# A change to a kernel

A Trainium2 kernel in Tile. Each change is traced through the code before it is run; then its result is given, and at the end why.

## The inputs

From the reference program:

~~~python
D_MODEL = 1024
BATCH = 1
SEQ = 256
DEPTH = 2
CHUNK = 64
EPS = 1e-6
POOL_WINDOWS = (2, 4, 8, 16)
POOL_GROUP = D_MODEL // 4
POOL_WIDTH = 4 * POOL_GROUP
SGU_LEN = 128
SGU_HEAD_DIM = 128
SGU_WIDTH = D_MODEL
SGU_HEADS = SGU_WIDTH // SGU_HEAD_DIM
GLA_HEADS = 4
GLA_KW = D_MODEL // 2
GLA_VW = D_MODEL
GLA_DK = GLA_KW // GLA_HEADS
GLA_DV = GLA_VW // GLA_HEADS
GLA_RANK = 16
GLA_TAU = 16.0
SB_HEAD_DIM = 128
SB_WIDTH = D_MODEL
SB_HEADS = SB_WIDTH // SB_HEAD_DIM
SB_QBLOCK = 128
EVEN_SIZES = (POOL_WIDTH, SGU_WIDTH, SGU_WIDTH, POOL_WIDTH + SGU_WIDTH)
ODD_SIZES = (GLA_KW, GLA_KW, GLA_VW, GLA_RANK, SB_WIDTH, SB_WIDTH, SB_WIDTH, GLA_VW + SB_WIDTH)
EVEN_IN = sum(EVEN_SIZES)
ODD_IN = sum(ODD_SIZES)
EVEN_MIX = POOL_WIDTH + SGU_WIDTH
ODD_MIX = GLA_VW + SB_WIDTH
N_EVEN = (DEPTH + 1) // 2
N_ODD = DEPTH // 2
DEPTH_2 = 1
MIX_WIDTH = D_MODEL
D_CONV = MIX_WIDTH // 2
D_SSM = MIX_WIDTH - D_CONV
CONV_HEAD_DIM = 64
CONV_HEADS = D_CONV // CONV_HEAD_DIM
def setup_inputs(seed=0):
    out = dict(first_inputs(seed))
    for name, value in second_inputs(seed + 1).items():
        if name != "x":
            out[name + "_2"] = value
    return out
def setup_inputs(seed=0):
    import zlib
    import numpy as np
    out = dict(_drawn_inputs(seed))
    spreads = {}
    factors = {'pool_scale': 4.191,
     'sgu_norm_g': 8.0,
     'sgu_b': 3.499,
     'gla_gate_b': 8.0,
     'gla_norm_g': 8.0,
     'ffn1_norm_2': 7.069,
     'lambda_re_2': 64.0,
     'lambda_im_2': 22.832,
     'log_dt_2': 26.8,
     'ssm_b_re_2': 32.608,
     'ssm_b_im_2': 33.008,
     'ssm_c_re_2': 34.808,
     'ssm_c_im_2': 32.248,
     'glu_b_2': 28.426,
     'out_norm_conv_2': 27.477,
     'out_norm_ssm_2': 24.925,
     'ffn2_norm_2': 8.0}
    for name, (base, spread) in spreads.items():
        noise = np.random.default_rng([zlib.crc32(name.encode()), seed]).standard_normal(out[name].shape)
        drawn = base * np.exp(spread * noise) if base else spread * noise
        out[name] = __import__('jax').numpy.asarray(drawn.astype(out[name].dtype))
    for name, factor in factors.items():
        out[name] = (out[name] * factor).astype(out[name].dtype)
    return out
~~~

## The kernel

This version passes the check below. Parts that the changes do not touch are left out, as marked.

~~~python
import math
from collections import deque
from contextlib import ExitStack
from itertools import chain
import numpy as np
import concourse.bass as bass
import concourse.tile as tile
from concourse import mybir
from concourse._compat import with_exitstack
F32 = mybir.dt.float32
F32R = mybir.dt.float32r
U32 = mybir.dt.uint32
# ... lines 13 to 16 left out
D = 1024
T = 256
# ... lines 19 to 24 left out
for _n, _w in (
    ("c", 8), ("cond", 8),
    ("ada0_sc", 8), ("ada0_sh", 8), ("g0", 8),
# ... lines 28 to 34 left out
    ("sg", 1), ("nsg", 1), ("one", 1), ("mhalf", 2),
# ... lines 36 to 50 left out
def host_arrays(i):
# ... lines 52 to 54 left out
    a["x"] = i["x"].reshape(2, 128, D)
    w = i["even_in_w"][0]
    a["we"] = _units_in(np.concatenate([w[:, 2048:3072], w[:, 0:2048], w[:, 3072:]], 1))
# ... lines 58 to 60 left out
    s = w[:, 2064:5136].reshape(D, 3, 2, 512)
# ... lines 62 to 66 left out
    for n in ("1", "2"):
        wg = i[f"ffn{n}_w_gate_2"][0].reshape(D, NFF, 1, 256)
        wu = i[f"ffn{n}_w_up_2"][0].reshape(D, NFF, 1, 256)
        a[f"wf{n}"] = _units_in(np.concatenate([wg, wu], 2).reshape(D, 2 * DFF))
# ... lines 71 to 75 left out
    ada = i["ada_w"].reshape(2, D, 3, D)
    wm = i["w_mod_2"][0].reshape(D, 9, D)
# ... lines 78 to 80 left out
    ab = i["ada_b"].reshape(2, 3, D)
    bm = i["b_mod_2"][0].reshape(9, D)
    two = lambda v: np.concatenate([v.T, v.T], 0)
    val = {
        "c": _col(i["c"][0]), "cond": _col(i["cond_2"][0]),
        "ada0_sc": _col(ab[0, 1]), "ada0_sh": _col(ab[0, 0]), "g0": _col(i["norm_g"][0]),
# ... lines 87 to 100 left out
        "one": np.ones((128, 1), f), "mhalf": np.full((128, 2), -0.5, f),
    }
    a["cols"] = np.ascontiguousarray(np.concatenate([val[n].astype(f, copy=False) for n in COLS], 1))
    a["rows"] = np.stack([
        i["sgu_b"][0].reshape(D), i["final_g"], i["final_norm_2"]])
# ... lines 106 to 113 left out
    cst = [np.eye(128), np.ones((128, 128)), r[:, None] > r[None, :], sw, r[:, None] < r[None, :],
           (r[:, None] <= r[None, :]) & (r[:, None] // 64 == r[None, :] // 64),
           np.tile(np.arange(T) % 64 != 0, (128, 1))]
    a["cst"] = np.ascontiguousarray(np.concatenate([np.asarray(m, f) for m in cst], 1))
    t = np.arange(T)
    pt = np.zeros((4, T, T), f)
    for g, wd in enumerate(WINDOWS):
# ... lines 121 to 128 left out
def build(ctx, tc, I, out, dbg=None):
# ... lines 130 to 145 left out
    V, A, P, PE = nc.vector, nc.scalar, nc.gpsimd, nc.tensor
    ctx.enter_context(tc.manual_schedule())
    big = lambda shape, name: bigp.tile(shape, F32, tag="big", name=name)
    t2 = lambda shape, name: tp.tile(shape, F32, tag="t2", name=name)
    aux = lambda shape, name: paux.tile(shape, F32, tag="aux", name=name)
    bank = lambda shape, name: pacc.tile(shape, F32, tag="acc", name=name)
# ... lines 152 to 154 left out
    nc.sync.dma_start(cols, I["cols"])
    col = lambda n, j=None, w=1: (
        cols[:, COLS[n][0]:COLS[n][0] + COLS[n][1]] if j is None else cols[:, COLS[n][0] + j:COLS[n][0] + j + w])
    x = [xp.tile([128, D], F32, name=f"x{t}") for t in range(2)]
    cst = cp.tile([128, 6 * 128 + T], F32, name="cst")
    ident, ones, tri, swap, strict, glam = (cst[:, 128 * j:128 * j + 128] for j in range(6))
    cstart = cst[:, 768:768 + T]
# ... lines 162 to 164 left out
    c1, c2 = sil[:, 0:8], sil[:, 8:16]
    def row(n):
        r = bcp.tile([128, D], F32, tag="bc", name=f"row_{n}", bufs=1)
        j = ROWS.index(n)
        nc.sync.dma_start(r, I["rows"][j:j + 1, :].to_broadcast([128, D]))
# ... lines 170 to 189 left out
    after = clock.after
# ... lines 191 to 195 left out
    def silu(dst, src):
        A.activation(dst, src, AF.Silu)
        table[0] = None
    def split(dst_hi, dst_lo, src):
        A.activation(dst_hi, src, AF.Copy)
        V.tensor_tensor(dst_lo, src, dst_hi.bitcast(F32), ALU.subtract)
    class Stream:
# ... lines 203 to 206 left out
        def add(self, kind, src, use=None):
            self.items.append((kind, src, use))
        def load(self):
            while self.loaded < len(self.items) and len(self.raws) + self.held < self.RAW:
                src = self.items[self.loaded][1]
                raw = rawp.tile([128, 2048], F32, tag="raw", name="raw")
                if callable(src):
                    src(raw)
                else:
                    nc.sync.dma_start(raw, src)
                self.raws.append(raw)
                self.loaded += 1
        def one(self, defer=None):
            self.load()
            kind, _, use = self.items[self.at]
            self.at += 1
            raw = self.raws.popleft()
            if kind == "w":
                hi = hp.tile([128, 2048], F32R, tag="hi", name="hi")
                lo = hp.tile([128, 2048], F32R, tag="lo", name="lo")
                A.activation(hi, raw, AF.Copy)
                rest = lambda: V.tensor_tensor(lo, raw, hi.bitcast(F32), ALU.subtract)
                if defer is None:
                    rest()
                else:
                    defer.append(rest)
                    self.held += 1
                self.ready.append((hi, lo))
                self.live += 1
            elif kind == "f":
                self.ready.append(raw)
                self.held += 1
            else:
                use(raw)
            self.load()
        def tick(self, n, mods=True, defer=None):
            while n and self.at < len(self.items):
# ... lines 244 to 246 left out
                kind = self.items[self.at][0]
                if kind == "w" and self.live >= self.LIVE or kind == "f" and self.held >= self.RAW or (
                        kind == "m" and not mods):
                    return
                n -= kind != "f"
                self.one(defer)
        def take(self, n):
            while len(self.ready) < n:
                self.one()
            return [self.ready.popleft() for _ in range(n)]
# ... lines 257 to 261 left out
    S = Stream()
    def block(release=0, units=1, mods=True):
        S.done(release)
        clock.run()
        if mods:
            next(side[0], None)
        S.tick(units, mods)
        clock.n += 1
    side = [iter(())]
    mods, ssm = {}, {}
# ... lines 272 to 274 left out
            pending.popleft()()
    def mod(kind, b, cv, bias, name, g=None, half=False):
        st = {}
        def use(u):
            def run(raw):
                if u == 0:
                    settle(1)
                    st["acc"] = accp.tile([128, D], F32, tag="acc", name="macc")
                acc = st["acc"]
                for jj in range(2):
                    j = 2 * u + jj
                    src = raw[:, jj * D:(jj + 1) * D]
                    if j == 0:
                        A.activation(acc, src, AF.Copy, scale=cv[:, 0:1])
                    else:
                        V.scalar_tensor_tensor(acc, src, cv[:, j:j + 1], acc, ALU.mult, ALU.add)
                if u == 3:
                    pending.append(final)
                    after(4, lambda: settle(0 if pending and pending[0] is final else 1))
            return run
        def final():
            acc = st["acc"]
            if kind == "gate":
                G = bcp.tile([128, D], F32, tag="gate", name=f"G_{name}")
                for h in range(2):
                    c = slice(h * 512, h * 512 + 512)
                    ps = aux([128, 512], "pgate")
                    PE.matmul(ps, lhsT=ones, rhs=acc[:, c], start=True, stop=False)
                    for k in range(4):
                        PE.matmul(ps[:, k * 128:k * 128 + 128], lhsT=col(bias, 4 * h + k).to_broadcast([128, 128]),
                                  rhs=ident, start=False, stop=k == 3)
                    A.activation(G[:, c], ps, AF.Copy, scale=0.5 if half else 1.0)
                mods["G_" + name] = G
                return
            ps = aux([128, 8], "pcol")
            for k in range(8):
                PE.matmul(ps[:, k:k + 1], lhsT=acc[:, k * 128:(k + 1) * 128], rhs=ones[:, 0:1], start=True, stop=True)
            v = cp.tile([128, 8], F32, name=f"{kind}_{name}")
            mods[f"{kind}_{name}"] = v
            V.tensor_tensor(v, ps, col(bias), ALU.add)
            if kind == "S":
                V.scalar_tensor_tensor(v, v, 1.0, col(g), ALU.add, ALU.mult)
        return [("m", I["mod"][b, u], use(u)) for u in range(4)]
    def weave(ws, ms=(), *spans):
        at, k = [[] for _ in ws], 0
        for lo, hi, n in spans:
            for j in range(n):
                at[lo + (hi - lo) * j // n].append(ms[k])
                k += 1
        assert k == len(ms)
        for w, others in zip(ws, at):
            for it in others:
                S.add(*it)
            S.add(*w)
    def load_ssm(raw, n, h):
        nc.sync.dma_start(raw, ssm[n][h])
    W = lambda arr, us: [("w", arr[u], None) for u in us]
    chunk_units = lambda arr, cs: W(arr, [2 * c + h for c in cs for h in range(2)])
    first = {}
    def first_mod(kind, b, n):
# ... lines 335 to 367 stand in the diff
        ins, outs = ([chunk_units(w, [c + j]) for j in order] for w, c in ((win, c0), (wout, 0)))
        return ins[0] + ins[1] + outs[0] + ins[2] + outs[1] + ins[3] + outs[2] + outs[3]
    def ffn_order(wi, wd):
        o = chunk_units(wi, [0, 1])
        for c in range(2, NFF):
            o += chunk_units(wi, [c]) + W(wd, [c - 2])
        return o + W(wd, [NFF - 2, NFF - 1])
    weave([("f", I["poolw"][0], None)] + chunk_units(I["we"], range(EARLY, 6)) + gate_order(I["we"], 6, I["weo"], EG),
          mod("S", 3, c1, "ada1_sc", "o", g="g1") + mod("H", 4, c1, "ada1_sh", "o")
          + mod("gate", 2, c1, "ada0_g", "e") + mod("S", 6, c2, "m_sc1", "f1", g="n_f1"), (0, 16, 12), (16, 23, 4))
    weave(chunk_units(I["wo"], range(10)) + gate_order(I["wo"], 10, I["woo"], OG),
          mod("H", 7, c2, "m_sh1", "f1")
          + mod("gate", 5, c1, "ada1_g", "o") + mod("gate", 8, c2, "m_g1", "f1", half=True)
          + mod("S", 9, c2, "m_sc2", "m", g="n_mix") + mod("H", 10, c2, "m_sh2", "m"), (6, 30, 20))
    weave(ffn_order(I["wf1"], I["wd1"]), mod("gate", 11, c2, "m_g2", "m")
          + mod("S", 12, c2, "m_sc3", "f2", g="n_f2") + mod("H", 13, c2, "m_sh3", "f2"), (6, 27, 12))
    weave(chunk_units(I["wm"], range(3)))
    for n, then in (("dW", chunk_units(I["wm"], [3])), ("dV", [])):
        for h in range(2):
            S.add("f", lambda raw, n=n, h=h: load_ssm(raw, n, h))
        weave(then)
    weave(W(I["glu"], [0]) + W(I["wmo"], range(4)))
    weave(ffn_order(I["wf2"], I["wd2"]), mod("gate", 14, c2, "m_g3", "f2", half=True), (6, 27, 4))
    wg = cp.tile([128, 8, 16], F32, name="wglr")
    wgh, wgl = (cp.tile([128, 8, 16], F32R, name=n) for n in ("wglrh", "wglrl"))
    def rstd_of(ss):
        w, parts = ss.shape[1], ss.shape[2]
        ms = sp.tile([128, w], F32, tag="ms", name="ms")
        if parts == 2:
            P.tensor_scalar(ms, ss[:, :, 0], ss[:, 0, 1:2], EPS, ALU.add, ALU.add)
        else:
            P.tensor_scalar(ms, ss[:, :, 0], EPS, None, ALU.add)
        r = sp.tile([128, w], F32, tag="rstd", name="rstd")
        P.tensor_tensor(r, ms, cols[:, COLS["mhalf"][0]:COLS["mhalf"][0] + w], ALU.pow)
        return r
    def sumsq(src, ss, n=D):
        junk = tp.tile([128, D], F32, tag="xn", name="junk", bufs=1)
        A.activation(junk[:, 0:src.shape[-1]], src, AF.Square, scale=1.0 / math.isqrt(n), accum_out=ss)
    def new_ss(w=1, parts=1):
        return sp.tile([128, w, parts], F32, tag=f"ss{w}{parts}", name="ss")
    def norm_a(t, ss):
        r = rstd_of(ss)
        xn = tp.tile([128, D], F32, tag="xn", name="xn", bufs=1)
        V.tensor_scalar(xn, x[t], r, None, ALU.mult)
        return xn
    def norm_b(xn, alloc=None):
        ps = [(alloc or aux)([128, 4, 128], "pT") for _ in range(2)]
        for k in range(8):
            PE.transpose(ps[k // 4][:, k % 4, :], xn[:, k * 128:(k + 1) * 128], ident)
        return ps
    def norm_c(t, ps, name):
        Sc, H = mods["S_" + name], mods["H_" + name]
        hs = [t2([128, 4, 128], "hT") for _ in range(2)]
        for k in range(4):
            A.activation(hs[0][:, k, :], ps[0][:, k, :], AF.Identity, scale=Sc[:, k:k + 1], bias=H[:, k:k + 1])
            V.tensor_scalar(hs[1][:, k, :], ps[1][:, k, :], Sc[:, 4 + k:5 + k], H[:, 4 + k:5 + k], ALU.mult, ALU.add)
        for hf in range(2):
            split(xh[:, hf * 4:hf * 4 + 4, tslice(t)], xl[:, hf * 4:hf * 4 + 4, tslice(t)], hs[hf])
    def mm3(ps, ah, al, bh, bl, start, stop):
        PE.matmul(ps, lhsT=ah, rhs=bh, start=start, stop=False)
        PE.matmul(ps, lhsT=ah, rhs=bl, start=False, stop=False)
        PE.matmul(ps, lhsT=al, rhs=bh, start=False, stop=stop)
    def tok(us, t, wait=False, mid=None, mods=True, steps=None):
        ps = mmt([128, 512], "ptok")
        ks = [(k, us[k // 4], slice((k % 4) * 512, (k % 4) * 512 + 512)) for k in range(8)]
        if wait:
            for k, (hi, _), c in ks:
                PE.matmul(ps, lhsT=xh[:, k, tslice(t)], rhs=hi[:, c], start=k == 0, stop=False)
                PE.matmul(ps, lhsT=xl[:, k, tslice(t)], rhs=hi[:, c], start=False, stop=False)
            for k, (_, lo), c in ks:
                PE.matmul(ps, lhsT=xh[:, k, tslice(t)], rhs=lo[:, c], start=False, stop=k == 7)
        else:
            for k, (hi, lo), c in ks:
# ... lines 441 to 444 left out
                if k == 4 and mid is None and steps is None:
                    S.done(t)
                    S.tick(1, mods)
                mm3(ps, xh[:, k, tslice(t)], xl[:, k, tslice(t)], hi[:, c], lo[:, c], k == 0, k == 7)
        return ps
    class Chan:
        def __init__(self, us, q, wait=False):
            self.ps = mmt([128, 2, T], "pchan")
            self.todo = deque()
            for j in range(2):
                three = [[], [], []]
                for k in range(8):
# ... lines 457 to 459 left out
                    for n, (a, b) in enumerate(((hi[:, c], xh), (hi[:, c], xl), (lo[:, c], xh))):
# ... lines 461 to 465 left out
                self.todo += [(j, a, b, n == 0, n == 23) for n, (j, a, b) in enumerate(order)]
        def run(self, n=16):
            for _ in range(min(3 * n, len(self.todo))):
# ... lines 469 to 476 left out
    def first_two(post, mid=None):
# ... lines 478 to 483 left out
        for j in range(2):
            post(j, 1, tok(us[j], 1, mods=j == 1 or mid is None))
# ... lines 486 to 496 left out
    class Out:
        def __init__(self):
            self.acc = [[bank([128, 512], f"acc{t}{h}") for h in range(2)] for t in range(2)]
            self.started = [False, False]
        def unit(self, t, u, yh, yl, last=False):
            hi, lo = u
            for k in range(2):
                for h in range(2):
                    c = slice(k * D + h * 512, k * D + h * 512 + 512)
                    mm3(self.acc[t][h], yh[:, k, :], yl[:, k, :], hi[:, c], lo[:, c], not self.started[t] and k == 0,
                        last and k == 1)
            self.started[t] = True
        def finish(self, t, gate):
            ss = new_ss(1, 2)
            for h in range(2):
                c = slice(h * 512, h * 512 + 512)
                tmp = t2([128, 512], "otmp")
                V.tensor_tensor(tmp, self.acc[t][h], gate[:, c], ALU.mult)
# ... lines 515 to 517 left out
    def y_split(y, yh, yl):
        ps = aux([128, 2, 128], "pyT")
# ... lines 520 to 522 left out
    class Next:
        def __init__(self, name, pre=None):
            self.name, self.pre, self.ps = name, pre, None
        def a(self, t, ss):
            if self.pre is not None:
                ss = self.pre(t, ss)
            self.xn = norm_a(t, ss)
        def b(self, t):
            norm_c(t, norm_b(self.xn), self.name)
    def tail(op, parts, gname, nxt):
        settle()
        G = mods["G_" + gname]
# ... lines 535 to 537 left out
        for t in range(2):
            for j, (u, y) in enumerate(parts):
# ... lines 540 to 553 left out
            nxt.a(t, ss)
            block(0, t, False)
    def gated(order, mix, gname, nxt, begin=None):
        ys, us = [], [None]
        def gate(n):
            q = n % 2
            if q == 0:
                us[0] = S.take(2)
            ps = chan(us[0], q)
            y = t2([128, 2, T], "y")
            silu(y, ps)
            V.tensor_tensor(y, y, mix(order[n // 2], q), ALU.mult)
            ys.append([yp.tile([128, 2, T], F32R, tag=g, name=g) for g in ("yh", "yl")])
            split(*ys[n], y)
            block(2 * q, 1 + q)
        part = lambda n, t: [v[:, :, tslice(t)] for v in ys[n]]
        for n in range(3):
            gate(n)
            if n == 1 and begin is not None:
                begin()
        op = Out()
        for n in range(3, 8):
            u = S.take(1)[0]
            for t in range(2):
                op.unit(t, u, *part(n - 3, t))
                block(t)
            gate(n)
        parts = [(S.take(1)[0], [part(n, t) for t in range(2)]) for n in range(5, 8)]
        tail(op, parts, gname, nxt)
    def show(n):
        if dbg is not None:
            for t in range(2):
                nc.sync.dma_start(dbg[n][t], x[t])
    def even(nxt):
        v, a = ([big([128, D], f"{n}{t}") for t in range(2)] for n in "va")
        def vnorm(t, r):
            V.tensor_scalar(v[t], v[t], r, None, ALU.mult)
        def post_v(j, t, ps):
            A.activation(v[t][:, j * 512:j * 512 + 512], ps, AF.Copy)
            if j == 1:
                ss = new_ss()
                sumsq(v[t], ss[:, 0])
                r = rstd_of(ss)
                after(1, lambda: vnorm(t, r))
        def post_a(j, t, ps):
            A.activation(a[t][:, j * 512:j * 512 + 512], ps, AF.Copy)
            if t == 1:
                after(1, lambda: pool1(j))
        pss = [[bank([128, 512], "ptok") if c < 2 else mmt([128, 512], "ptok") for _ in range(2)] for c in range(EARLY)]
        def half(c, n):
            hi, lo = S.take(1)[0]
            for t in range(2):
                for w in (hi, lo):
                    for k in range(4):
                        cs = slice(k * 512, k * 512 + 512)
                        for xx in ((xh, xl) if w is hi else (xh,)):
                            PE.matmul(pss[c][t], lhsT=xx[:, 4 * n + k, tslice(t)], rhs=w[:, cs],
                                      start=n == 0 and w is hi and k == 0 and xx is xh, stop=n == 1 and w is lo and k == 3)
                if n == 1:
                    post_v(c, t, pss[c][t]) if c < 2 else post_a(0, t, pss[c][t])
                    block(t)
            if n == 0:
                S.done(1)
        first_half(0)
# ... lines 618 to 623 stand in the diff
                        channel_multiplier=-1)
        sb = row("sgu_b").rearrange("p (h s) -> p h s", s=128)
        pt = big([128, 2, 4, 128], "pt")
        nc.sync.dma_start(pt, I["pt"].rearrange("p (t g s) -> p t g s", t=2, g=4))
        pc = cp.tile([128, 4, 16], F32, name="pcorner")
        nc.sync.dma_start(pc, I["pcorner"])
        for c in range(EARLY):
            half(c, 1)
        def sgu(j, q):
            ps = aux([128, 2, T], "psgu")
            z = t2([128, 2, T], "z")
            for h in range(2):
                hh = 4 * j + 2 * q + h
                for t in range(2):
                    PE.matmul(ps[:, h, tslice(t)], lhsT=v[t][:, hh * 128:hh * 128 + 128], rhs=sw[:, hh, :], start=True,
                              stop=True)
            for h in range(2):
                hh = 4 * j + 2 * q + h
                V.scalar_tensor_tensor(z[:, h, :].rearrange("p (t s) -> p t s", t=2),
                                       ps[:, h, :].rearrange("p (t s) -> p t s", t=2), col("sgu_g", hh),
                                       sb[:, hh:hh + 1, :].to_broadcast([128, 2, 128]), ALU.mult, ALU.add)
            s_ = slice(2 * q, 2 * q + 2)
            V.tensor_tensor(u[j][:, s_, :], u[j][:, s_, :], z, ALU.mult)
        st = {}
        def pool1(gp):
            pTt = big([128, 4, T], "pT")
            for gg in range(2):
                g = 2 * gp + gg
                ps = bank([128, 2, T], "ppool")
                for ct in range(2):
                    cs = slice(g * 256 + ct * 128, g * 256 + ct * 128 + 128)
                    PE.matmul(ps[:, ct, 0:128], lhsT=a[0][:, cs], rhs=pt[:, 0, g, :], start=True, stop=True)
                    PE.matmul(ps[:, ct, 128:256], lhsT=a[1][:, cs], rhs=pt[:, 1, g, :], start=True, stop=False)
                    PE.matmul(ps[:, ct, 128:144], lhsT=a[0][:, cs], rhs=pc[:, g, :], start=False, stop=True)
                A.activation(pTt[:, gg * 2:gg * 2 + 2, :], ps, AF.Copy)
            after(1, lambda: pool2(gp, pTt))
        ya = [None, None]
        def pool2(gp, pTt):
            pw = st["pw"].rearrange("p (g k d) -> p g k d", g=4, k=2)
            ya[gp] = big([128, 4, T], "ya")
            for gg in range(2):
                ps = bank([128, 2, T], "pya")
                for dt in range(2):
                    for ct in range(2):
                        PE.matmul(ps[:, dt, :], lhsT=pw[:, 2 * gp + gg, ct, dt * 128:dt * 128 + 128],
                                  rhs=pTt[:, gg * 2 + ct, :], start=ct == 0, stop=ct == 1)
                for dt in range(2):
                    k = 2 * gg + dt
                    A.activation(ya[gp][:, k, :], ps[:, dt, :], AF.Copy, scale=col("pool_s", 4 * gp + k))
            if gp == 1:
                S.free(1)
        st["pw"] = S.take(1)[0]
        by_token(lambda t, ps: post_a(1, t, ps))
        u = [big([128, 4, T], f"u{j}") for j in range(2)]
        for j in range(2):
            def post_u(q, ps):
                A.activation(u[j][:, 2 * q:2 * q + 2, :], ps, AF.Copy)
                after(1, lambda j=j: sgu(j, q))
            by_channel(post_u)
        gated(EG, lambda c, q: (ya + u)[c][:, 2 * q:2 * q + 2, :], "e", nxt)
    def odd(nxt_in, nxt):
        gw = bcp.tile([16, 768], F32, tag="bc", name="gatew", bufs=1)
        nc.sync.dma_start(gw[:, 0:512], I["gatew"])
        glr = gw[:, 512:768]
        v = [big([128, D], f"gv{t}") for t in range(2)]
        def post_v(j, t, ps):
            A.activation(v[t][:, j * 512:j * 512 + 512], ps, AF.Copy)
        first_two(post_v, nxt_in)
        ps = aux([16, T], "pglr")
        for k in range(8):
            mm3(ps, wgh[:, k, :], wgl[:, k, :], xh[:, k, :], xl[:, k, :], k == 0, k == 7)
        A.activation(glr, ps, AF.Copy)
        sq = [[None, None], [None, None]]
        def post_cm(w, hf):
            def post(q, ps):
                if q == 0:
                    sq[hf][w] = big([128, 4, T], "sqk")
                A.activation(sq[hf][w][:, 2 * q:2 * q + 2, :], ps, AF.Copy)
# ... lines 702 to 704 left out
        def decay():
            B, l = st["B"], st["l"] = big([128, 4, T], "bcum"), big([128, 4, T], "lsig")
            for hp_ in range(2):
                ps = aux([128, 2, T], "pdec")
# ... lines 709 to 711 left out
                for h in range(2):
                    hh = 2 * hp_ + h
                    V.tensor_scalar(B[:, hh, :], ps[:, h, :], col("gate_b", hh), None, ALU.add)
            A.activation(l, B, AF.Abs)
            after(1, decay2)
        def decay2():
            B, l = st["B"], st["l"]
            log_exp()
            A.activation(l, l, AF.Exp, scale=-1.0)
            A.activation(l, l, AF.Ln, bias=1.0)
# ... lines 722 to 725 left out
        def decay3():
            B, l = st["B"], st["l"]
            eP = st["q"] = big([128, 4, T], "eP")
            A.activation(eP, B, AF.Exp, scale=1.0 / 16)
# ... lines 730 to 733 left out
        def decay4():
            B, l = st["B"], st["l"]
            A.activation(l, l, AF.Exp, scale=1.0 / 16)
            A.activation(B, B, AF.Exp, scale=-1.0 / 16)
# ... lines 738 to 749 left out
        def post_k(p, ps):
# ... lines 751 to 753 left out
            if p == 1:
                att = st["att"] = big([128, 2, 4, 128], "att")
                P.memset(att, 0.0)
                after(1, gla_att)
        def gla_att():
            q, kb, l, att = st["q"], st["kb"], st["l"], st["att"]
            ke = st["ke"] = [yp.tile([128, 4, 128], F32, tag=n, name="ke") for n in ("yh", "yl")]
            for t in range(2):
                ps = aux([128, 4, 128], "pke")
                for h in range(4):
                    PE.transpose(ps[:, h, :], l[:, h, tslice(t)], ident)
                A.activation(ke[t], ps, AF.Copy)
            for t in range(2):
                ps = bank([128, 4, 128], "patt")
# ... lines 768 to 772 left out
        def gla_state(hp_):
            ke = st["ke"]
            Sx = st["S"] = [t2([128, 2, 256], "state") for _ in range(3)]
            for n in range(3):
                t, po = n // 2, (n % 2) * 64
                ps = aux([128, 2, 256], "pst")
# ... lines 779 to 782 left out
                if n == 0:
                    A.activation(Sx[0], ps, AF.Copy)
# ... lines 785 to 790 left out
        def gla_out(hp_):
            q, Sx, att = st["q"], st["S"], st["att"]
            for t in range(2):
                ps = bank([128, 2, 256], "pgo")
# ... lines 795 to 821 left out
        def gla_turn(hp_):
            ps = [aux([128, 2, T], "pyT") for _ in range(2)]
# ... lines 824 to 828 left out
            for k in range(4):
                A.activation(yc[hp_][k // 2][:, k % 2, :], ps[k // 2][:, k % 2, :], AF.Copy,
                             scale=col("gla_g", 4 * hp_ + k))
# ... lines 832 to 837 left out
        def sb_z(i):
            hf, h = i // 4, i % 4
            z = aux([128, 384], "pz")
# ... lines 841 to 845 left out
            A.activation(l, z, AF.Abs, scale=sc)
            A.activation(l, l, AF.Exp, scale=-1.0)
            A.activation(l, l, AF.Ln, bias=1.0)
# ... lines 849 to 854 left out
        def sb_after(i):
            lb, lm = hd[i]
            pa = aux([128, 384], "paft")
            PE.matmul(pa[:, 0:256], lhsT=tri, rhs=lm[:, 0:256], start=True, stop=False)
            PE.matmul(pa[:, 128:256], lhsT=ones, rhs=lm[:, 256:384], start=False, stop=True)
# ... lines 860 to 864 left out
        def sb_out(i):
            hf, h = i // 4, i % 4
            lb = hd.pop(i)[0]
            if h == 0:
                po[hf] = [bank([128, 2, T], f"psb{q}") for q in range(2)]
# ... lines 870 to 873 left out
            if h == 3:
                yd[hf] = sv[hf].rearrange("p t (k s) -> p (t k) s", s=T)
                for q in range(2):
                    A.activation(yd[hf][:, 2 * q:2 * q + 2, :], po[hf][q], AF.Copy)
# ... lines 878 to 885 left out
        def post_sv(hf):
            def post(t, ps):
                if t == 0:
                    sv[hf] = big([128, 2, 512], "sv")
                    if hf == 0:
                        after(0, sb)
                A.activation(sv[hf][:, t, :], ps, AF.Copy)
# ... lines 893 to 897 left out
        next(tables)
        by_token(post_sv(1), True)
        def begin():
            side[0] = tables
# ... lines 902 to 940 left out
    def reduce(E, dst, src, tmp):
        E.tensor_scalar(tmp, src, 1.0 / (2.0 * math.pi), MAGIC, ALU.mult, ALU.add)
        E.tensor_scalar(tmp, tmp, MAGIC, None, ALU.subtract)
        for j, c in enumerate((C1, C2, C3)):
            if E is P:
                q = ssm["tq"]
                E.tensor_scalar(q, tmp, -c, None, ALU.mult)
                E.tensor_tensor(dst, q, dst if j else src, ALU.add)
            else:
                E.scalar_tensor_tensor(dst, tmp, -c, dst if j else src, ALU.mult, ALU.add)
        E.tensor_scalar(dst, dst, 3.1415925, -3.1415925, ALU.min, ALU.max)
    def ssm_first():
        keep, work = (bcp.tile([128, D], F32, tag="gate", name=n) for n in ("par", "parw"))
# ... lines 954 to 960 left out
        dt, a, ea, em, th, ph, tm, s1, s2, oc, co, nr, den = (tile_s() for _ in range(13))
        ssm["tq"] = tile_s()
        log_exp()
        A.activation(dt, col("ldt"), AF.Exp)
        mul(a, col("lre"), dt)
        mul(th, col("lim"), dt)
        A.activation(ea, a, AF.Exp)
        A.activation(r8, a, AF.Exp, scale=8.0)
        yield
        reduce(P, ph, th, tm)
        mul(den, col("lre"), col("lre"))
        mul(tm, col("lim"), col("lim"))
# ... lines 973 to 975 left out
        A.activation(em, a, AF.Tanh, scale=0.5)
        A.activation(s1, ph, AF.Sin)
        A.activation(s2, ph, AF.Sin, scale=0.5)
# ... lines 979 to 1005 left out
        mul(fr, nr, col("lre"))
        mul(tm, ni, col("lim"))
        P.tensor_tensor(fr, fr, tm, ALU.add)
        mul(fi, ni, col("lre"))
        mul(tm, nr, col("lim"))
        P.tensor_tensor(fi, fi, tm, ALU.subtract)
        P.tensor_scalar(fi, fi, col("sg"), None, ALU.mult)
        mul(fr, fr, den)
        mul(fis, fi, den)
        P.tensor_scalar(pi, pi, col("sg"), None, ALU.mult)
# ... lines 1016 to 1024 left out
        for h in range(2):
# ... lines 1026 to 1031 left out
            A.activation(tmp, C_, AF.Sin, scale=0.5)
# ... lines 1033 to 1035 left out
            V.tensor_scalar(S_, S_, col("nsg"), None, ALU.mult)
            for j, v in enumerate((C_, S_)):
# ... lines 1038 to 1041 left out
    def outer(dst, d0, nd, m1, p1, m2, p2, gs):
# ... lines 1043 to 1046 left out
        tt = (big if nd > 1 else t2)(sh, "ssm_t")
# ... lines 1048 to 1050 left out
    def bc_pair(j):
        r = big([128, 2, 32, 16], "ssm_bc")
        nc.sync.dma_start(r, I["bc"][:, 2 * j:2 * j + 2].rearrange("p f (g c) -> p f g c", g=32))
        return r
    def ssm_in():
        par = big([128, 22 * G], "par")
# ... lines 1057 to 1063 left out
        bb = big([128, 2, 32, 16], "ssm_bb")
# ... lines 1065 to 1083 left out
        for gq in range(4):
            Wt = big([128, 8, 8, 16], "ssm_W")
# ... lines 1086 to 1088 left out
            for q in range(2):
                ps = aux([128, 4, 128], "pWT")
# ... lines 1091 to 1093 left out
                A.activation(WT, ps.rearrange("p g s -> p (g s)"), AF.Copy)
                c = (gq % 2) * D + q * 512
                A.dma_start(dW[gq // 2][:, c:c + 512], WT)
    def ssm_out():
# ... lines 1098 to 1101 left out
        V.tensor_scalar(ef, ef, col("nsg"), None, ALU.mult)
# ... lines 1103 to 1107 left out
        for gq in range(5):
            if gq < 4:
                vv, v0 = big([128, 8, 8, 16], "ssm_V"), t2([128, 8, 1, 16], "ssm_v0")
                gs = slice(gq * 8, gq * 8 + 8)
                yield from outer(vv, 1, 8, E1, pr3, E2, pi3, gs)
                for _ in outer(v0, 0, 1, E1, pr3, E2, pi3, gs):
                    pass
                c = (gq % 2) * D
                P.dma_start(dV[gq // 2][:, c:c + D], vv.rearrange("p g d c -> p (g d c)"))
            yield
            yield
            if gq < 4:
                for q in range(2):
                    ps = aux([16, 4, 128], "pK")
# ... lines 1122 to 1128 left out
                    A.activation(kk, ps, AF.Copy)
# ... lines 1130 to 1137 left out
        C_, S_, R = (big([128, G, 32], n) for n in ("rotC", "rotS", "R8"))
        for j, v in enumerate((C_, S_)):
# ... lines 1140 to 1145 left out
    def mixer(nxt_in, nxt):
        C_, S_, R = ssm["C"], ssm["S"], ssm["R"]
# ... lines 1148 to 1150 left out
        ur = big([128, 8, 4, 32], "ur")
        b = big([128, 2, 512], "b")
# ... lines 1153 to 1160 left out
        def u_copy(ps):
            ut = t2([128, 512], "ut")
            A.activation(ut, ps, AF.Copy)
            return ut
        def u_turn(t, ut):
            ps = aux([128, 4, 128], "puT")
# ... lines 1167 to 1169 left out
            src = ps.rearrange("p q (k s) -> p q k s", s=8)
            A.activation(dst[:, 0:2], src[:, 0:2], AF.Copy)
            V.tensor_copy(dst[:, 2:4], src[:, 2:4])
        st = {}
        def u_chunks():
            Z = st["Z"] = big([128, 8, 8, 16], "Z")
            for h in range(2):
                ps = aux([128, 4, 8, 16], "puZ")
# ... lines 1178 to 1181 left out
                if h == 0:
                    A.activation(dst, ps, AF.Copy)
                else:
                    V.tensor_copy(dst, ps)
        def u_steps():
            U2 = st["U2"] = big([128, 8, 4, 32], "U2")
            for h in range(2):
                ps = bank([128, 4, 4, 32], "puS")
# ... lines 1190 to 1193 left out
                if h == 0:
                    A.activation(dst, ps, AF.Copy)
# ... lines 1196 to 1202 left out
        tz = [yp.tile([128, 4, 128], F32, tag=g, name="taps") for _ in range(3) for g in ("yh", "yl")]
        for n in range(6):
            nc.sync.dma_start(tz[n], ssm["dT"][:, 4 * n:4 * n + 4, :])
        A.activation(b[:, 0, :], tok(ub, 0, mid=nxt_in), AF.Copy)
        rest = tp.tile([128, 8, 128], F32, tag="xn", name="taps", bufs=1)
# ... lines 1208 to 1215 left out
        ps = tok(ub, 1, steps={1: turn_1, 3: u_chunks, 6: u_steps})
        A.activation(b[:, 1, :], ps, AF.Copy)
# ... lines 1218 to 1225 left out
        V.tensor_scalar(hb, col("glu_b"), 0.5, None, ALU.mult)
        V.tensor_scalar(gain, col("on_ssm"), 0.25, None, ALU.mult)
        bT = big([128, 4, T], "bT")
        def b_turn(p):
            ps = aux([128, 2, T], "pbT")
# ... lines 1231 to 1234 left out
            A.activation(bT[:, 2 * p:2 * p + 2, :], ps, AF.Copy)
        def post_c(q, ps):
            A.activation(cc[:, 2 * q:2 * q + 2, :], ps, AF.Copy)
        def rotate(h):
            ps = aux([128, 16, 32], "pswap")
# ... lines 1240 to 1253 left out
        def to_states(h, w, n, between):
            ps = bank([128, 16, 32], "pB")
# ... lines 1256 to 1260 left out
        def from_states(h, between):
            pr = slice(64 * h, 64 * h + 64)
            pv = [bank([128, 4, 128], "pv") for _ in range(2)]
            for g8 in range(8):
# ... lines 1265 to 1270 left out
                if g8 % 4 == 3:
                    A.activation(Zy.rearrange("p s g c -> p g s c")[pr, g8 - 3:g8 + 1],
                                 pv[g8 // 4][pr].rearrange("p g (s c) -> p g s c", c=16), AF.Copy)
                if g8 in between:
                    between[g8]()
        def y_turn(h):
            pr = slice(64 * h, 64 * h + 64)
            ps = st["y", h] = aux([128, 8, 2, 32], "py")
# ... lines 1279 to 1282 left out
        c0, c1 = Chan(uc, 0), Chan(uc, 1)
# ... lines 1284 to 1286 left out
        Bt = big([128, 32, 32], "Bt")
        A.activation(Bt[:, hs(0), :], ps0, AF.Copy)
# ... lines 1289 to 1294 left out
        cc = big([128, 4, T], "cc")
        A.activation(Bt[:, hs(1), :], ps1, AF.Copy)
# ... lines 1297 to 1300 left out
        c1.run(3)
        turn(1)
        c1.run(6)
        back(0)
        post_c(1, c1.run())
        S.done(2)
        later()()
        Zy = big([128, 8, 8, 16], "Zy")
        def scaled(p, src, g, h_, l_):
            for j in range(2):
                A.activation(h_[p][:, j, :], src[:, 2 * p + j, :], AF.Copy, scale=g[:, 2 * p + j:2 * p + j + 1])
            def low():
                for j in range(2):
                    ct = 2 * p + j
                    V.scalar_tensor_tensor(l_[p][:, j, :], src[:, ct, :], g[:, ct:ct + 1], h_[p].bitcast(F32)[:, j, :],
                                           ALU.mult, ALU.subtract)
            return low
        def conv(p, ps):
# ... lines 1319 to 1321 left out
            w = lambda i, j: col("conv_w", i * 4 + 2 * p + j)
            for j in range(2):
                A.activation(yc[:, j, :], cc[:, 2 * p + j, :], AF.Copy, scale=w(2, j))
# ... lines 1325 to 1331 left out
            low = scaled(p, cc, col("on_conv"), mh, ml)
# ... lines 1333 to 1335 left out
        def squares(p, src, junk):
            junk.append(t2([128, 2, T], "junk3"))
            A.activation(junk[p], src[:, 2 * p:2 * p + 2, :], AF.Square)
        def half_norm(junk, n):
            ps = aux([128, 2], "pss")
            for t in range(2):
                for ct in range(4):
                    PE.matmul(ps[:, t:t + 1], lhsT=junk[ct // 2][:, ct % 2, tslice(t)], rhs=ones[:, 0:1],
# ... lines 1344 to 1346 left out
            P.tensor_tensor(r, ms, col("mhalf"), ALU.pow)
            return ms, r
        def unit(t, u, k, h_, l_, start=False, stop=False, mid=None):
            hi, lo = u
            for kk in range(2):
                for h in range(2):
                    c = slice(kk * D + h * 512, kk * D + h * 512 + 512)
                    mm3(acc[t][h], h_[k][:, kk, tslice(t)], l_[k][:, kk, tslice(t)], hi[:, c], lo[:, c],
# ... lines 1355 to 1357 left out
        def finish(t):
            ss = new_ss(1, 2)
            for h in range(2):
                c = slice(h * 512, h * 512 + 512)
                tmp = t2([128, 512], "otmp")
                V.scalar_tensor_tensor(tmp, acc[t][h], rc[:, t:t + 1], mods["G_m"][:, c], ALU.mult, ALU.mult)
# ... lines 1364 to 1366 left out
        un, g1 = big([128, 4, T], "un"), big([128, 4, T], "gelu")
        gh, gl = ([None, None] for _ in range(2))
        def gelu(p):
            s = slice(2 * p, 2 * p + 2)
            for j in range(2):
                ct = 2 * p + j
                V.scalar_tensor_tensor(un[:, ct, :].rearrange("p (k s) -> p s k", s=8), ur[:, :, ct, :], col("ssm_d", ct),
                                       st["y", p][:, :, j, :], ALU.mult, ALU.add)
            A.activation(g1[:, s, :], un[:, s, :], AF.Square, scale=math.sqrt(0.044715))
            yield
            V.scalar_tensor_tensor(g1[:, s, :], g1[:, s, :], 1.0, un[:, s, :], ALU.add, ALU.mult)
            A.activation(g1[:, s, :], g1[:, s, :], AF.Tanh, scale=math.sqrt(2.0 / math.pi))
            yield
            V.scalar_tensor_tensor(g1[:, s, :], g1[:, s, :], 1.0, un[:, s, :], ALU.add, ALU.mult)
            gh[p], gl[p] = (bigp.tile([128, 2, T], F32R, tag="big", name=n) for n in ("gh", "gl"))
            A.activation(gh[p], g1[:, s, :], AF.Copy)
# ... lines 1383 to 1385 left out
        def both(order, **gens):
            for n in order:
                next(gens[n])
# ... lines 1389 to 1399 left out
        mh, ml = ([yp.tile([128, 2, T], F32R, tag=g, name=g) for _ in range(2)] for g in ("yh", "yl"))
# ... lines 1401 to 1418 left out
        w0, w1 = S.take(2)
        acc = [[bank([128, 512], f"acc{h}") for h in range(2)] for _ in range(2)]
        mh2, ml2 = ([bigp.tile([128, 2, T], F32R, tag="big", name=n) for _ in range(2)] for n in ("mh", "ml"))
        for p in range(2):
            ps = mmt([128, 2, T], "pglu")
            for j in range(2):
                ct = 2 * p + j
                for k in range(4):
                    c = slice(k * 512 + ct * 128, k * 512 + ct * 128 + 128)
                    mm3(ps[:, j, :], ghi[:, c], glo[:, c], gh[k // 2][:, k % 2, :], gl[k // 2][:, k % 2, :], k == 0,
                        k == 3)
            for j in range(2):
                ct = 2 * p + j
                A.activation(un[:, ct, :], ps[:, j, :], AF.Tanh, scale=0.25, bias=hb[:, ct:ct + 1])
                V.scalar_tensor_tensor(g1[:, ct, :], un[:, ct, :], 1.0, g1[:, ct, :], ALU.add, ALU.mult)
            squares(p, g1, js)
        S.done(1)
        lo_3 = later()
        unit(0, w0, 0, mh, ml, start=True)
        mc, rc = half_norm(jc, 512)
        sc = sp.tile([128, 2], F32, tag="ratio", name="ratio", bufs=1)
        P.tensor_tensor(sc, mc, rc, ALU.mult)
        lo_2()
        unit(1, w0, 0, mh, ml, start=True)
        S.done(1)
        lo_a = later()
        rg = half_norm(js, 512 * 16)[1]
        P.tensor_tensor(sc, sc, rg, ALU.mult)
        lo_3()
        def scale_g():
            ps = aux([128, T], "pratio")
            for t in range(2):
                PE.matmul(ps[:, tslice(t)], lhsT=sc[:, t:t + 1].to_broadcast([128, 128]), rhs=ident, start=True, stop=True)
            for p in range(2):
                for ct in (2 * p, 2 * p + 1):
                    V.scalar_tensor_tensor(un[:, ct, :], g1[:, ct, :], gain[:, ct:ct + 1], ps, ALU.mult, ALU.mult)
                split(mh2[p], ml2[p], un[:, 2 * p:2 * p + 2, :])
        unit(0, w1, 1, mh, ml, mid=scale_g)
        settle()
        ws = S.take(2)
        unit(0, ws[0], 0, mh2, ml2)
        lo_a()
        unit(0, ws[1], 1, mh2, ml2, stop=True)
        ss = finish(0)
        nxt.a(0, ss)
        unit(1, w1, 1, mh, ml)
        S.done(1)
        lo_b = later()
        unit(1, ws[0], 0, mh2, ml2)
        S.done(1)
        nxt.b(0)
        lo_b()
        lo_c = later()
        unit(1, ws[1], 1, mh2, ml2, stop=True)
        S.done(1)
        ss = finish(1)
        lo_c()
        nxt.a(1, ss)
        S.tick(1, False)
        block(0, 0, False)
# ... lines 1479 to 1512 stand in the diff
    no, nf1, nm, nf2 = (Next(n) for n in ("o", "f1", "m", "f2"))
    def final_g(t, ss):
        r = rstd_of(ss)
        V.scalar_tensor_tensor(x[t], x[t], r, fg[0], ALU.mult, ALU.mult)
        ss = new_ss()
        sumsq(x[t], ss[:, 0])
        return ss
    class Last:
        def a(self, t, ss):
            r = rstd_of(ss)
            for h in range(2):
                c = slice(h * 512, h * 512 + 512)
                V.scalar_tensor_tensor(x[t][:, c], x[t][:, c], r, fg[0][:, c], ALU.mult, ALU.mult)
                nc.sync.dma_start(out[t][:, c], x[t][:, c])
# ... lines 1527 to 1533 stand in the diff
    after(30, lambda: fg.__setitem__(0, row("final_g")))
    odd(lambda: no.b(1), nf1)
    show("x2")
    side[0] = chain(side[0], ssm_out())
    ffn("f1", lambda: nf1.b(1), nm)
    for _ in side[0]:
        pass
    show("x3")
    mixer(lambda: nm.b(1), nf2)
    show("x4")
    after(4, lambda: fg.__setitem__(0, row("final_2")))
    ffn("f2", lambda: nf2.b(1), Last())
@with_exitstack
def kernel_body(ctx: ExitStack, tc: tile.TileContext, I: dict, out: bass.AP):
    build(ctx, tc, I, out)
def kernel(**inputs):
    import concourse.bacc as _bacc
    from concourse.bass_utils import run_bass_kernel_spmd as _run
    nc = _bacc.Bacc("TRN2", target_bir_lowering=False, num_devices=1)
    host = host_arrays(inputs)
    arrays = {f"in_{k}_dram": v for k, v in host.items()}
    I = {
        k: nc.dram_tensor(f"in_{k}_dram", v.shape, mybir.dt.from_np(v.dtype), kind="ExternalInput").ap()
        for k, v in host.items()
    }
    out = nc.dram_tensor("out_0_dram", (2, 128, D), F32, kind="ExternalOutput").ap()
    with tile.TileContext(nc) as tc:
        kernel_body(tc, I, out)
    r = _run(nc, [arrays], core_ids=[0])
    return r.results[0]["out_0_dram"].reshape(1, T, D)
~~~

## The check

Each version is built for the chip and then run in the instruction-level simulator with its race detector on. The run must end, and the outputs must be finite and agree with the reference within bounds. A version can fail by a data race, a semaphore race, a deadlock, NaN or inf, wrong values, a read of memory that it has not written, or a refusal by the build. The simulator fills memory that was never written with NaN and refuses most reads of bytes that still belong to an earlier tile. Tile gives a tile its slot at its first write; tiles of one tag take their slots in the order in which the code first writes them, while other ready work may be reordered; a deadlock over slots is found when the kernel is built.

## Change 1, to the kernel above

~~~diff
--- before.py
+++ after.py
@@ -335,33 +335,25 @@
         def use(kh):
             def run(raw):
                 if kind not in first:
-                    first[kind] = big([128, D], "macc")
+                    first[kind] = aux([128, 2, 2, 4], "pfirst")
                     mods[kind + "_e"] = cp.tile([128, 8], F32, name=kind + "_e")
-                acc = first[kind][:, n * 512:n * 512 + 512]
-                for jj in range(4):
-                    j = 4 * kh + jj
-                    src = raw[:, jj * 512:jj * 512 + 512]
-                    if j == 0:
-                        A.activation(acc, src, AF.Copy, scale=c1[:, 0:1])
-                    else:
-                        V.scalar_tensor_tensor(acc, src, c1[:, j:j + 1], acc, ALU.mult, ALU.add)
+                for k in range(4):
+                    for jj in range(4):
+                        c, j = jj * 512 + k * 128, 4 * kh + jj
+                        PE.matmul(first[kind][:, n, kh, k:k + 1], lhsT=raw[:, c:c + 128], rhs=c1[:, j:j + 1],
+                                  start=jj == 0, stop=jj == 3)
             return run
         return [("m", I["mod"][b, 2 * n + kh], use(kh)) for kh in range(2)]
-    def first_final(kind, n, bias):
-        ps = aux([128, 4], "pcol")
-        for k in range(4):
-            c = n * 512 + k * 128
-            PE.matmul(ps[:, k:k + 1], lhsT=first[kind][:, c:c + 128], rhs=ones[:, 0:1], start=True, stop=True)
+    def first_add(kind, n):
         v = mods[kind + "_e"][:, 4 * n:4 * n + 4]
-        V.tensor_tensor(v, ps, col(bias, 4 * n, 4), ALU.add)
+        V.tensor_tensor(v, first[kind][:, n, 0], col("ada0_s" + ("c" if kind == "S" else "h"), 4 * n, 4), ALU.add)
+        V.tensor_tensor(v, first[kind][:, n, 1], v, ALU.add)
         if kind == "S":
             V.scalar_tensor_tensor(v, v, 1.0, col("g0", 4 * n, 4), ALU.add, ALU.mult)
     EARLY = 3
-    for n in range(2):
-        for it in first_mod("S", 0, n) + first_mod("H", 1, n):
-            S.add(*it)
-        for it in W(I["we"], [2 * c + n for c in range(EARLY)]):
-            S.add(*it)
+    w0, w1 = (W(I["we"], [2 * c + n for c in range(EARLY)]) for n in range(2))
+    for it in first_mod("S", 0, 0) + first_mod("H", 1, 0) + w0 + first_mod("S", 0, 1) + first_mod("H", 1, 1) + w1:
+        S.add(*it)
     EG = (2, 3, 0, 1)
     OG = (2, 0, 1, 3)
     def gate_order(win, c0, wout, order):
@@ -618,6 +610,7 @@
         for c in range(EARLY):
             half(c, 0)
         first_half(1)
+        nc.sync.dma_start(cst[:, 256:], I["cst"][:, 256:])
         sw = big([128, 8, 128], "sguw")
         nc.sync.dma_start(sw, I["sguw"])
         P.affine_select(sw, sw, pattern=[[0, 8], [1, 128]], compare_op=ALU.is_ge, fill=0.0, base=0,
@@ -1479,34 +1472,31 @@
     ss0 = [new_ss(1, 1) for _ in range(2)]
     for t in range(2):
         nc.sync.dma_start(x[t], I["x"][t])
-    nc.sync.dma_start(cst, I["cst"])
+    nc.sync.dma_start(cst[:, 0:256], I["cst"][:, 0:256])
     S.load()
-    setup = ssm_first()
-    next(setup)
+    side[0] = ssm_first()
+    next(side[0])
     silu(sil, cols[:, 0:16])
     for t in range(2):
         sumsq(x[t], ss0[t][:, 0])
     rs0 = [rstd_of(ss0[t]) for t in range(2)]
     xT = [big([128, 4, T], "xT") for _ in range(2)]
     for t in range(2):
-        S.one()
         xn = tp.tile([128, D], F32, tag="xn", name="xn", bufs=1)
         V.tensor_scalar(xn, x[t], rs0[t], None, ALU.mult)
-        for n, ps in enumerate(norm_b(xn)):
+        for n, ps in enumerate(norm_b(xn, bank)):
             A.activation(xT[n][:, :, tslice(t)], ps, AF.Copy)
+    for _ in range(4):
+        S.one()
     def first_half(n):
-        for i in range(2 if n == 0 else 4):
-            S.one()
-            if i == 0 and n == 0 or i == 2:
-                first_final("S", n, "ada0_sc")
-        first_final("H", n, "ada0_sh")
-        Sc, H = mods["S_e"], mods["H_e"]
+        first_add("S", n)
+        first_add("H", n)
+        Sc, H = (mods[kind + "_e"][:, 4 * n:4 * n + 4] for kind in "SH")
         for k in range(4):
-            j = 4 * n + k
             if k % 2 == 0:
-                A.activation(xT[n][:, k, :], xT[n][:, k, :], AF.Identity, scale=Sc[:, j:j + 1], bias=H[:, j:j + 1])
+                A.activation(xT[n][:, k, :], xT[n][:, k, :], AF.Identity, scale=Sc[:, k:k + 1], bias=H[:, k:k + 1])
             else:
-                V.tensor_scalar(xT[n][:, k, :], xT[n][:, k, :], Sc[:, j:j + 1], H[:, j:j + 1], ALU.mult, ALU.add)
+                V.tensor_scalar(xT[n][:, k, :], xT[n][:, k, :], Sc[:, k:k + 1], H[:, k:k + 1], ALU.mult, ALU.add)
         for k in range(0, 4, 2):
             split(xh[:, 4 * n + k:4 * n + k + 2, :], xl[:, 4 * n + k:4 * n + k + 2, :], xT[n][:, k:k + 2, :])
     nc.sync.dma_start(wg, I["wglr"])
@@ -1527,7 +1517,6 @@
         def b(self, t):
             pass
     fg = [None]
-    side[0] = setup
     even(no)
     show("x1")
     nf1.pre = final_g
~~~

### Trace

1. The hunks, in order.
   - `first_mod.run`: the SBUF `macc` accumulation becomes PE matmuls into a PSUM tile `first[kind] = aux([128, 2, 2, 4], "pfirst")`, indexed by n, kh, k.
   - `first_final` becomes `first_add`: two vector adds from that tile into `mods[kind + "_e"]`.
   - The stream setup is rewritten as one chained list.
   - `even` gains a DMA of `cst[:, 256:]` after `first_half(1)`, and the start of the kernel loads only `cst[:, 0:256]`.
   - `side[0] = ssm_first()` moves to the front, and its later assignment goes.
   - `norm_b(xn, bank)` uses tag `acc` in place of `aux`.
   - The `S.one()` calls inside the t loop and inside `first_half` are removed, and four are added before `first_half` is defined.
   - `first_half` slices Sc and H per n.

2. Matmul arithmetic. The old code formed sum over j of src_j times c1[:, j], then contracted partitions with `ones`. The new one sets `lhsT=raw[:, c:c + 128]` with `c = jj * 512 + k * 128` and `rhs=c1[:, j:j + 1]`, so column k of (n, kh) holds the sum over jj of raw_jj.T @ c1_j. For kh=0, k=0, c is 0, 512, 1024, 1536 with j 0..3; for kh=1, k=3, c is 384..1920 with j 4..7. Adding kh 0 and 1 gives the same total. All operands are F32 SBUF, the output is [128, 1] in PSUM, and K and M are both 128: legal.

3. Do the starts clobber one another in one bank? The Trainium skill says `first_mm` clears written-bits over the bank and the quadrants written, and leaves the data. Here k is the outer loop and jj the inner: group k runs start, add, add, stop before group k+1 starts. No two groups are open at once. A later kh or n clears bits of finished columns only, whose values stay. Closed by the loop nesting.

4. `first_add` operands. `first[kind][:, n, 0]` is [128, 4] in PSUM and `col("ada0_sc", 4 * n, 4)` is [128, 4] in SBUF; the second add takes `[:, n, 1]` and v. Each has one PSUM input, which the vector engine may take. The names "ada0_s"+"c"/"h" match COLS, width 8. Legal.

5. Who writes each half of the PSUM tile before `first_add` reads it? The stream begins, by index: 0,1 = S n=0 kh 0,1; 2,3 = H n=0 kh 0,1; 4,5,6 = w0; 7,8 = S n=1; 9,10 = H n=1; 11,12,13 = w1. `one()` does `self.at += 1` and for kind "m" calls `use(raw)`, so the matmuls are emitted only then. `load()` only fetches raw tiles.
   - Startup: `for _ in range(4): S.one()` consumes 0..3; at = 4. Both `first` tiles get their [:, 0, :, :] part.
   - `first_half(0)`: reads [:, 0, 0] and [:, 0, 1] for S and H. All written by items 0..3. Closed for n=0.

6. Continuing into `even`. `half(0, 0)` does `S.take(1)`: ready is empty, so one `one()` runs item 4, kind "w"; at = 5. `half(1, 0)` runs item 5 and `half(2, 0)` item 6; at = 7. In each, for n == 0, the only other stream call is `S.done(1)`; `block(t)` is under `if n == 1`.
   Then `first_half(1)` runs `first_add("S", 1)` at once. It reads `first["S"][:, 1, 0]`, which items 7 and 8 write. Those have not been consumed.

7. Could something have advanced the stream by then? The removed line was `for i in range(2 if n == 0 else 4): S.one()`: with n=1 its four calls consumed precisely items 7..10. Nothing printed replaces them. The body of `S.done` is left out, but `block` and `tok` each call `S.tick` separately right after it, as a distinct step. Even a one-item advance in each of the three `done(1)` calls would not suffice: after `half(0, 0)` it would take item 5, the next take would find it ready, the second would take item 6, and the third would reach item 7. Item 8, and H's 9 and 10, would still be unwritten. No `block`, `tok` or other call of `tick` occurs before `first_half(1)`; the pss allocations call no stream method in the printed lines.

8. What the read meets. The `first` tiles have their slots from the n=0 matmuls, so the access is to a live tile, but columns 8..15 of it (n=1) have received no matmul write. Instructions are traced in code order, so items 7..10 come later, when `half(0, 1)` calls `S.take(1)` and must pass over four "m" items to reach w1. Dependency tracking finds none of those matmuls ahead of the vector read, so nothing makes it wait for them; a later write is ordered after the read. The vector add thus reads PSUM that this tile never wrote. `norm_b` has moved to `bank`, so no printed startup line fills those columns under another name either.

9. The split `cst` load. Columns 0..255 are ident and ones, used by `norm_b` and `mod`. tri, swap, strict, glam and cstart are columns 256 and up, loaded after `first_half(1)`. The first `next(side[0])` runs to the first yield of `ssm_first`, whose printed lines use cols only (some are left out); the next step needs a `block`, which first occurs in `half(c, 1)`, after the DMA is issued. Tile orders those reads after it. Closed on the printed lines.

10. `norm_b(xn, bank)`: two calls make four `acc` tiles, read by the copies to xT, then four `ptok` banks follow in the same tag. The earlier tiles are all consumed before first writes of the later ones, so no cycle appears. The two `pfirst` tiles stay live over `half(c, 0)`, which allocates nothing from aux. The aux depth is left out, but nothing printed asks for a third before `first_half(1)`.

11. Weighing. Steps 2 to 4, 9 and 10 show no fault. Steps 6 to 8 are certain on any schedule: `first_add("S", 1)` is emitted before the matmuls that fill its operand. NaN further on would be only a consequence. The forecast is a read of memory never written, at the first vector add of `first_half(1)`.

Verdict before the run: it reads memory that it has not written, or goes out of bounds (chance of passing: 4 in 100).

### Result

The version read memory that it had not written, or went out of bounds.

~~~text
RuntimeError: Attempt to read data for psum tensor pfirst_173 (id: 5) accessed memory that's uninitialized
~~~

## Trying a fix

Steps 6 to 8 found it: `pfirst_173` is a `first[kind]` tile, read by `first_add` inside `first_half(1)` before stream items 7 to 10 write its n=1 columns. Four `S.one()` calls after the three `half(c, 0)` calls and before that read would run them.

~~~diff
--- before.py
+++ after.py
@@ -610,4 +610,6 @@
         for c in range(EARLY):
             half(c, 0)
+        for _ in range(4):
+            S.one()
         first_half(1)
         nc.sync.dma_start(cst[:, 256:], I["cst"][:, 256:])
~~~

Items 0 to 3 run at startup and 4 to 6 in the halves, so the four calls consume 7 to 10 and fill every n=1 column before it is read. The calls keep their old place in stream order and need no new tile. The left-out depths of `aux` and the raw slots, and a second fault hidden until now, remain the risks, both small. Chance of passing: 88 in 100.

The patched version passed the check.

The pass confirms that running items 7 to 10 before `first_half(1)` closes the read and that no second fault lay behind it in the simulator; the patched version was not run on a chip. The patch cures the fault, and these four calls stood at the same point of the stream before the change. It puts back the four calls that the change had dropped for n=1, and leaves the rest of the change as it is. The start of `first_half`, for n=1 only, would serve as well.

## Why change 1 failed

The deciding rule comes from the code and the message: in straight code where the waits are left to Tile, an operand's writers must be emitted before its read, because Tile's dependency tracking makes a wait only for a writer that is already there. Before the change, the loop in `first_half` consumed those items itself. A chip would be harmed too: the Trainium skill's PSUM page says that within a process nothing resets PSUM data between kernels, so whatever the bank held before, which is zeros in a fresh process and otherwise stale values, would enter the modulation of channels 512 to 1023.

The trace in hindsight. Steps 5 to 8 decided it. Step 6 has one slip: `first["S"][:, 1, 0]` is written by item 7 alone, while item 8 writes `first["S"][:, 1, 1]`; the forecast does not turn on it, since neither item had run on the printed lines. Step 7 has a slip as well: in `block`, `clock.run()` and, with `mods` true, a step of `side[0]` stand between `S.done` and `S.tick`, so only `tok` calls `S.tick` right after; no `block` runs before the read, so nothing turns on it. Step 7 rested partly on the left-out body of `S.done`; the failure shows that the three calls did not run all of items 7 to 10 in time, and the patched version, which supplies just four more calls, passes. Steps 9 and 10 also leaned on left-out lines; the patched version keeps the split `cst` load and the `bank` allocation, which settles them for the simulator only. No second fault was named, and none showed.

To carry over. When a rewrite removes calls that advance a work stream, count the items consumed before each read and check that every item which writes the operand has run by then, half by half.
